# A change to a kernel

A Trainium2 kernel in raw Bass. Each change is traced through the code before it is run; then its result is given, and at the end why.

## The inputs

From the reference program:

~~~python
D_MODEL = 1024
BATCH = 1
SEQ = 512
DEPTH = 2
GRID_W = 64
CTX_LEN = 256
N_MIXERS = 2
EXPAND = 2
D_BRANCH = EXPAND * D_MODEL
FNET_GROUPS = 8
FNET_GROUP_DIM = D_BRANCH // FNET_GROUPS
RET_QK_DIM = 256
RET_HEADS = D_MODEL // RET_QK_DIM
RET_V_DIM = D_BRANCH // RET_HEADS
RET_CHUNK = 128
RET_IN_DIM = 2 * RET_HEADS * RET_QK_DIM + 2 * D_BRANCH
ROPE_BASE = 10000.0
EPS = 1e-6
N_FNET_LAYERS = (DEPTH + 1) // 2
N_RET_LAYERS = DEPTH // 2
kernel_name = 'hybrid_fnet_retention_dit_trunk'
_drawn_inputs = setup_inputs
def setup_inputs(seed: int = 0) -> dict:
    key = jax.random.key(seed)
    ks = jax.random.split(key, 16)
    f32 = jnp.float32
    nrm = lambda k, s: jax.random.normal(k, s, f32)
    return {
        'x': nrm(ks[0], (BATCH, SEQ, D_MODEL)),
        'c': nrm(ks[1], (BATCH, D_MODEL)),
        'ctx': nrm(ks[2], (BATCH, CTX_LEN, D_MODEL)),
        'c_ctx': nrm(ks[3], (D_MODEL,)),
        'norm_g': 1.0 + 0.02 * nrm(ks[4], (DEPTH, D_MODEL)),
        'ada_w': nrm(ks[5], (DEPTH, D_MODEL, 3 * D_MODEL)) * (0.5 * D_MODEL ** -0.5),
        'ada_b': 0.01 * nrm(ks[6], (DEPTH, 3 * D_MODEL)),
        'fnet_w_in': nrm(ks[7], (N_FNET_LAYERS, D_MODEL, 2 * D_BRANCH)) * D_MODEL ** -0.5,
        'fnet_w_out': nrm(ks[8], (N_FNET_LAYERS, D_BRANCH, D_MODEL)) * D_BRANCH ** -0.5,
        'ret_w_in': nrm(ks[9], (N_RET_LAYERS, D_MODEL, RET_IN_DIM)) * D_MODEL ** -0.5,
        'ret_w_out': nrm(ks[10], (N_RET_LAYERS, D_BRANCH, D_MODEL)) * D_BRANCH ** -0.5,
        'ret_decay': (-5.0 - jnp.arange(RET_HEADS, dtype=f32))[None, None, :]
                     + 0.1 * nrm(ks[11], (N_RET_LAYERS, 2, RET_HEADS)),
        'final_g': 1.0 + 0.02 * nrm(ks[12], (D_MODEL,)),
    }
def setup_inputs(seed=0):
    import zlib
    import numpy as np
    out = dict(_drawn_inputs(seed))
    spreads = {}
    factors = {'norm_g': 6.865, 'ada_b': 4.977, 'final_g': 2.888}
    for name, (base, spread) in spreads.items():
        noise = np.random.default_rng([zlib.crc32(name.encode()), seed]).standard_normal(out[name].shape)
        drawn = base * np.exp(spread * noise) if base else spread * noise
        out[name] = __import__('jax').numpy.asarray(drawn.astype(out[name].dtype))
    for name, factor in factors.items():
        out[name] = (out[name] * factor).astype(out[name].dtype)
    return out
~~~

## The kernel

This version passes the check below. Parts that the changes do not touch are left out, as marked.

~~~python
from contextlib import ExitStack
import numpy as np
import concourse.bass as bass
from concourse import mybir
F32 = mybir.dt.float32
F32R = mybir.dt.float32r
I32 = mybir.dt.int32
ALU = mybir.AluOpType
ACT = mybir.ActivationFunctionType
P = 128
D = 1024
KT = D // P
LAT, CTX = 512, 256
TOK = LAT + CTX
TT = TOK // P
DB = 2048
FT = DB // P
GROUPS, GDIM = 8, 256
HEADS, QK, DV = 4, 256, 512
GRID_W = 64
ROPE_BASE = 10000.0
EPS = 1e-6
HALF = LAT // 2 + 1
CHALF = CTX // 2 + 1
NF = HALF + CHALF
NB, CB = HALF + 1, CHALF + 1
FEAT_COLS = 2 * P + P + GROUPS
SLOT = 1024
SLOT_ADA0 = 0
SLOT_U = SLOT_ADA0 + 16
SLOT_Z = SLOT_U + 2 * GROUPS
Z_PER = 6
SLOT_OUT0 = SLOT_Z + Z_PER * GROUPS
SLOT_HEAD = SLOT_OUT0 + 2 * KT
HEAD_PER = 12
SLOT_OUT1 = SLOT_HEAD + HEAD_PER * HEADS
SLOTS = SLOT_OUT1 + 2 * KT
RAW_BUFS = 3
EARLY = 4
CHUNKS = EARLY + GROUPS
START = "PPPPPPPPDPPPDDDD"
DVE_SHIFT = 5
WARM = 64
DOTS = 4 * GROUPS
RING_OUT0, RING_HEAD, RING_OUT1 = SLOT_OUT0 - DOTS, SLOT_HEAD - DOTS, SLOT_OUT1 - DOTS
RING_END = SLOTS - DOTS
V_BANK = (0, 2, 3, 4, 5, 1)
POOL_TILES = (3, 2)
DONE0 = 4
SPLIT0 = 6
PHASES = {
    "start": (0, 3, 0, (0, 0, 0)),
    "u": (SLOT_U, 3, 1, (2, 1, 1)),
    "z": (SLOT_Z, 3, 2, (7, 7, 6)),
    "out0": (SLOT_OUT0, 2, 0, (23, 23, 22)),
    "head": (SLOT_HEAD, 3, 2, (31, 31, 22)),
    "out1": (SLOT_OUT1, 2, 0, (47, 47, 38)),
}
def raw_at(phase, n):
    _, bufs, first, before = PHASES[phase]
    buf = (n + first) % bufs
    return buf, 16 * (before[buf] + n // bufs + 1)
def raw_step(phase, per_iteration):
    return 16 * (per_iteration // PHASES[phase][1])
def dft_tables():
    p = np.arange(P)[:, None, None]
    def phase(tiles, cols, n):
        rows = p + P * np.arange(tiles)[None, :, None]
        return 2 * np.pi * ((rows * np.asarray(cols)[None, None, :]) % n) / n
    k = np.arange(P)
    sign = np.cos(np.pi * k)[:, None]
    feat = np.concatenate([np.cos(phase(1, k, GDIM))[:, 0], np.sin(phase(1, k, GDIM))[:, 0],
# ... lines 73 to 104 left out
def build(nc, x_lat, x_ctx, x_rows, small_in, cond_in, decay_in, stream, tables_in, middle_in,
          middle_w_in, rope_in, out):
    ctx = ExitStack()
    with ctx:
        def sb(name, shape, dt=F32):
            return ctx.enter_context(nc.sbuf_tensor(name, shape, dt))
        def sem(name):
            return ctx.enter_context(nc.semaphore(name))
# ... lines 113 to 123 left out
        row_mod = sb("row_mod", [P, DVE_SHIFT, 2])
        mod0 = sb("mod0", [P, 16, 2])
# ... lines 126 to 135 left out
        banks = ctx.enter_context(nc.psum_tensor("banks", [P, 8 * 512], F32))
        def bank(b, n=512, off=0, parts=P):
            return banks[0:parts, 512 * b + off:512 * b + off + n]
# ... lines 139 to 162 left out
        x_tok = gate[:, 0:TT * D].rearrange("p (t n) -> p t n", t=TT)
# ... lines 164 to 195 left out
        tok_ss, tok_rstd = dist[:, TOK:TOK + TT], dist[:, TOK + 8:TOK + 8 + TT]
# ... lines 197 to 200 left out
        ada_home = {3: fold[:, 0, :], 4: fold[:, 1, :], 5: gate[:, 11 * D:12 * D], 6: x_tok[:, 0, :],
                    7: x_tok[:, 2, :], 8: x_tok[:, 1, :], 10: x_tok[:, 3, :], 11: folded[:, 0, :],
                    12: folded[:, 1, :], 13: x_tok[:, 4, :], 14: folded[:, 2, :], 15: x_tok[:, 5, :]}
# ... lines 204 to 225 left out
        p_s = [take(2, LAT), take(2, LAT)]
        assert at[0] <= WREG
        turn = [xc[:, 512 * i:512 * (i + 1)] for i in range(4)]
        dexp = xc[:, 0:896]
        strip_lat = gate[:, TAIL:TAIL + 896]
        strip_ctx = gate[:, TAIL + 896:TAIL + 1536]
        p_f = gate[:, TAIL + 2560:TAIL + 3584].rearrange("p (b n) -> p b n", b=2)
        head_rstd = gate[:, TAIL + 3584:TAIL + 4096]
        g_norm = [small[:, 16:24], small[:, 24:32]]
        g_final = small[:, 32:40]
        bias0, bias1 = small[:, 40:64], small[:, 64:88]
        log_g = dk[:, 9, :]
        s_small, s_decay, s_feat = sem("small_in"), sem("decay_in"), sem("feat_in")
        s_tok = sem("token_tables_in")
        s_x = [sem(f"x_tokens_in{i}") for i in range(TT)]
        s_raw = [sem(f"raw_in{i}") for i in range(RAW_BUFS)]
        s_ada = {t: sem(f"ada_in{t}") for t in range(SLOT_U) if t not in (0, 1, 2, 9)}
        s_xt, s_rope, s_out = sem("x_columns_in"), sem("rope_in"), sem("out_stored")
        s_xl2, s_xc2 = sem("xl_again"), sem("xc_again")
        s_row = sem("nyq_row_in")
        ones_set, ident_set = sem("ones_set"), sem("ident_set")
        eps_set = sem("eps_set")
        hi_done, split_done, slot_done = sem("hi_done"), sem("split_done"), sem("slot_done")
        csf_done = sem("csf_done")
        tab_hi, tab_lo = sem("table_hi_done"), sem("table_lo_done")
# ... lines 251 to 256 stand in the diff
        mid_s_hi, mid_s_lo = sem("middle_s_hi"), sem("middle_s_lo")
        sum_done, diff_done = sem("fold_sum_done"), sem("fold_diff_done")
        u_hi_done, u_lo_done, f_done = sem("u_hi_done"), sem("u_lo_done"), sem("features_done")
        tok_sq, tok_root, tok_rstd_done = sem("tok_sq_done"), sem("tok_root_done"), sem("tok_rstd")
        xs_hi, xs_lo = sem("x_hi_done"), sem("x_lo_done")
        dft_done = sem("dft_done")
        s_cond, cond_rows_done = sem("cond_rows_in"), sem("cond_rows_done")
        dot_done, mod_zero = sem("dot_done"), sem("mod_zeroed")
        mods, shift_done = sem("mods_done"), sem("shift_done")
        hf_hi, hf_lo = sem("h_transform_hi"), sem("h_transform_lo")
        diag_done, rstd_row_mm, rstd_row = sem("diag_done"), sem("rstd_row_mm"), sem("rstd_row")
        x_normed, h_made = sem("x_normed"), sem("h_made")
        hhi_done, hlo_done = sem("h_hi_done"), sem("h_lo_done")
        q_copied, ds_done = sem("q_copied"), sem("ds_done")
        nyq_vec = sem("nyq_vec")
        z_done, gated = sem("z_done"), sem("gated")
        ghi, glo = sem("g_hi_done"), sem("g_lo_done")
        x1_done, sq_done, acc_done = sem("x1_done"), sem("sq_done"), sem("acc_done")
        scaled, sum_sq_done = sem("x_scaled"), sem("sum_sq_done")
        root_done, rstd_done = sem("root_done"), sem("rstd_done")
        spread_done, rows_spread = sem("spread_done"), sem("rows_spread")
        last_half, end_root = sem("last_tile_half"), sem("end_root")
        last_lat, lat_spread, lat_rows = sem("last_tile_latents"), sem("lat_spread"), sem("lat_rows")
        x2_half, sq_half, acc_half = sem("x2_half"), sem("sq_half"), sem("acc_half")
        t_vec, t_pool = sem("t_vec"), sem("t_pool")
        vec_gated = sem("o_gated_by_vector")
        warm, pool_step = sem("root_table_loaded"), sem("gpsimd_step")
        step, rest_done, ln_done = sem("vector_step"), sem("rest_done"), sem("ln_done")
# ... lines 285 to 293 left out
        oroot, orstd, onorm, ogated = (sem("o_root_done"), sem("o_rstd_done"), sem("o_norm_done"),
                                       sem("o_gated"))
        gained, out_vec, out_pool = sem("gained"), sem("out_vec"), sem("out_pool")
        block = ctx.enter_context(nc.Block())
        @block.sync
        def _(sp):
            def load(phase, n, t):
                bufs = PHASES[phase][1]
                buf = raw_at(phase, n)[0]
                sp.wait_ge(split_done, 2 * t + (2 - 2 * bufs + SPLIT0))
                sp.dma_start(raw[:, buf, :], stream[t]).then_inc(s_raw[buf], 16)
            sp.dma_start(small[:, :], small_in).then_inc(s_small, 16)
            def used(t):
                if START[t] == "P":
                    sp.wait_ge(ada_used, START[:t].count("P") + 1)
                else:
                    sp.wait_ge(early_dot, 2 * START[:t].count("D") + 2)
            def load_start(t):
                home_free = {6: (pair_done, 2), 7: (pair_done, 4), 8: (xs_lo, 2), 9: (ada_used, 1),
                             10: (xs_lo, 4), 11: (xs_lo, 1), 12: (xs_lo, 3), 13: (pair_done, 6),
                             14: (xs_lo, 5), 15: (xs_lo, 6)}
                if t in home_free:
                    sp.wait_ge(*home_free[t])
                dst, landed, _ = ada_slot(t)
                sp.dma_start(dst, stream[t]).then_inc(landed, 16)
# ... lines 319 to 335 stand in the diff
            sp.dma_start(mid_rows_f[0:GROUPS, :, :],
                         middle_in.rearrange("r (g n) -> r g n", g=GROUPS)).then_inc(s_mid, 16)
            sp.dma_start(mid_w_f, middle_w_in.rearrange("p (k g) -> p k g", k=KT)).then_inc(s_mid, 16)
            for n in range(RAW_BUFS):
                used((1, 2, 9)[n])
                load("u", n, SLOT_U + n)
            for n in range(RAW_BUFS, 2 * GROUPS):
                load("u", n, SLOT_U + n)
            with sp.Fori(0, GROUPS) as j:
                for n in range(Z_PER):
                    load("z", n, Z_PER * j + (SLOT_Z + n))
            with sp.Fori(0, KT) as j:
                for n in range(2):
                    load("out0", n, 2 * j + (SLOT_OUT0 + n))
            with sp.Fori(0, HEADS) as h:
                for n in range(HEAD_PER):
                    load("head", n, HEAD_PER * h + (SLOT_HEAD + n))
            with sp.Fori(0, KT) as j:
                for n in range(2):
                    load("out1", n, 2 * j + (SLOT_OUT1 + n))
            for h, own in enumerate(POOL_TILES):
                c = slice(LAT // 2 * h, LAT // 2 * (h + 1))
                for a, b in ((own, 6), (6, KT)):
                    sp.wait_ge(out_vec, (KT - POOL_TILES[0]) * h + b - own)
                    sp.dma_start(out[a:b].rearrange("m p t -> p m t")[:, :, c],
# ... lines 361 to 367 left out
        def _(pool):
# ... lines 369 to 373 left out
            def decay_first():
# ... lines 375 to 377 left out
                ts(d[0], d[0], -126.0, 0.0, ALU.max, ALU.add)
# ... lines 379 to 381 left out
                ts(d[1], d[1], 127.0, 8388608.0, ALU.add, ALU.mult)
# ... lines 383 to 387 left out
                ts(d[3], d[2], coef[10], coef[9], ALU.mult, ALU.add)
                for i in range(8, -1, -1):
                    tt(d[3], d[3], d[2], ALU.mult)
                    ts(d[3], d[3], 1.0, coef[i], ALU.mult, ALU.add)
                tt(d[3], d[3], dki[:, :].bitcast(F32), ALU.mult)
                ts(d[4], d[3], -1.0, 2.0, ALU.mult, ALU.add)
                pool.tensor_scalar(d[7], d[3], -1.0, 1.0, ALU.mult, ALU.add).then_inc(rest_done, 1)
            def decay_second():
# ... lines 396 to 401 left out
                ts(d[6], d[5], 1.0 / 13, 1.0 / 11, ALU.mult, ALU.add)
                for i in (9, 7, 5, 3, 1):
                    tt(d[6], d[6], d[5], ALU.mult)
                    ts(d[6], d[6], 1.0, 1.0 / i, ALU.mult, ALU.add)
                tt(d[6], d[6], d[4], ALU.mult)
                ts(d[6], d[6], -2.0, 0.0, ALU.mult, ALU.add)
                pool.wait_ge(ln_done, 1)
                ts(d[5], d[3], 0.25, 0.0, ALU.is_gt, ALU.add)
                tt(d[7], d[7], d[6], ALU.subtract)
                tt(d[7], d[7], d[5], ALU.mult)
                tt(log_g, d[7], d[6], ALU.add)
                ts(dk[:, 8, :], log_g, -1.0, 0.0, ALU.mult, ALU.add)
# ... lines 414 to 421 left out
            def fold_sum(n):
# ... lines 423 to 426 left out
                pool.tensor_tensor(fold[:, n % 2, 0:512], raw[:, buf, 0:512], raw[:, buf, 512:1024],
                                   ALU.add).then_inc(sum_done, 1)
# ... lines 429 to 432 left out
            pool.wait_ge(ada_used, 5)
# ... lines 434 to 439 left out
            pool.wait_ge(early_dot, 2 * DVE_SHIFT)
# ... lines 441 to 449 left out
            for k in range(KT):
                pool.tensor_tensor(tmp_t[:, k, :], tmp_t[:, k, :], rstd0, ALU.mult).then_inc(x_normed, 1)
                pool.wait_ge(x_normed, k + 1)
                for v, (a, b) in enumerate(((0, LAT), (LAT, TOK))):
                    pool.tensor_scalar(tmp_t[:, k, a:b], tmp_t[:, k, a:b], amul[:, 0, k, v:v + 1],
                                       mod0[:, k, v:v + 1], ALU.mult, ALU.add).then_inc(h_made, 1)
# ... lines 456 to 499 left out
            def norm_head(h):
                for i in range(1, 4):
# ... lines 502 to 504 left out
                    pool.tensor_tensor(head_rstd, head_rstd, p_f[:, i % 2, :],
                                       ALU.add).then_inc(oacc, 1)
# ... lines 507 to 512 left out
            def head(h, first):
                if not first:
                    norm_head(h - 1)
                def sums(n):
# ... lines 517 to 519 left out
                    pool.tensor_tensor(turn[2], turn[2], turn[3], ALU.add).then_inc(summed, 1)
# ... lines 521 to 533 left out
            for h in range(2):
                c = slice(LAT // 2 * h, LAT // 2 * (h + 1))
# ... lines 536 to 541 left out
        def _(act):
            def hi(phase, n, r, i=0, per=0, halves=(0, 1)):
                buf, landed = raw_at(phase, n)
                act.wait_ge(s_raw[buf], raw_step(phase, per) * i + landed if per else landed)
                for a in halves:
                    c = slice(a * SLOT // 2, (a + 1) * SLOT // 2)
                    act.wait_ge(slot_done, 2 * r + (a + 1 - 4 + DONE0))
                    act.activation(ring[:, n % 2, 0, c], raw[:, buf, c], ACT.Copy).then_inc(hi_done, 1)
            def fold_hi(n):
                t = SLOT_U + n
                for a in range(2):
                    c = slice(a * SLOT // 2, (a + 1) * SLOT // 2)
                    act.wait_ge((sum_done, diff_done)[a], n + 1)
                    act.wait_ge(slot_done, 2 * t + (a + 1 - 4 + DONE0))
                    act.activation(ring[:, n % 2, 0, c], fold[:, n % 2, c], ACT.Copy).then_inc(hi_done, 1)
            act.wait_ge(s_small, 16)
            act.activation(csf[:, :], small[:, 0:16], ACT.Silu).then_inc(csf_done, 1)
            act.wait_ge(csf_done, 1)
            act.wait_ge(eps_set, 1)
            act.activation(small[:, 0:1], eps[:, :], ACT.Sqrt).then_inc(warm, 1)
            act.sem_inc(hi_done, 2 * SLOT_U)
            def x_root(t):
                act.wait_ge(s_x[t], 16)
                act.activation(squares, x_tok[:, t, :], ACT.Square,
                               accum_out=tok_ss[:, t:t + 1]).then_inc(tok_sq, 1)
                act.wait_ge(tok_sq, t + 1)
                act.activation(tok_rstd[:, t:t + 1], tok_ss[:, t:t + 1], ACT.Sqrt, scale=1.0 / D,
                               bias=eps[:, :]).then_inc(tok_root, 1)
            def x_hi(i):
                for half, src in ((0, folded[:, i, :]), (1, x_tok[:, 2 * i + 1, :])):
                    act.wait_ge(pair_done, 2 * i + half + 1)
# ... lines 573 to 581 stand in the diff
            x_root(4)
            x_root(5)
            act.wait_ge(tok_rstd_done, 5)
            act.activation(x_tok[:, 4, :], x_tok[:, 4, :], ACT.Copy,
                           scale=tok_rstd[:, 4:5]).then_inc(xa_done, 1)
            x_hi(1)
            x_hi(2)
            act.wait_ge(s_tok, 16)
            for a, b in ((0, 2 * NB), (2 * NB, DFT_COLS)):
                act.activation(tables[0][:, a:b], xreg[:, FEAT_COLS + a:FEAT_COLS + b],
                               ACT.Copy).then_inc(tab_hi, 1)
            act.activation(odd_row, xreg[:, FEAT_COLS + DFT_COLS:TABLE_COLS], ACT.Copy).then_inc(tab_hi, 1)
            for v in range(2):
                act.wait_ge(s_cond, 32)
                act.activation(cond_rows[:, v, :], cond_rows[:, v, :], ACT.Silu).then_inc(cond_rows_done, 1)
            act.wait_ge(f_scaled, 2)
            for k in range(KT):
                act.wait_ge(dft_done, k + 1)
                b = 2 * (k % 3)
                src = banks[:, 512 * b:512 * b + 1024].rearrange("p (i n) -> p i n", i=2)
                for v, a, o, n in HF_PARTS:
                    act.activation(hf_pair[0][:, :, k, a:a + n], src[:, :, o:o + n], ACT.Copy,
                                   scale=fmul[:, k, v:v + 1]).then_inc(hf_hi, 1)
                if k == 2:
                    fold_hi(0)
            fold_hi(1)
            act.wait_ge(s_feat, 16)
            act.activation(feat[0], xreg[:, 0:FEAT_COLS], ACT.Copy).then_inc(feat_hi, 1)
            act.wait_ge(s_mid, 32)
            act.activation(mid_rows, mid_rows_f, ACT.Copy).then_inc(mid_hi, 1)
            act.activation(mid_w[0], mid_w_f, ACT.Copy).then_inc(mid_hi, 1)
            def u_hi(g):
# ... lines 614 to 616 left out
                for kind in range(2):
                    act.activation(u_s[g % 2][0][:, kind, :], bank(2 * (g % 2) + kind, NF),
                                   ACT.Copy).then_inc(u_hi_done, 1)
            def copy_q(g):
                act.wait_ge(f_done, g + 1)
                act.wait_ge(ds_done, 2 * g + 2)
                act.activation(q_f, bank(5, NF), ACT.Copy).then_inc(q_copied, 1)
# ... lines 624 to 626 left out
            for g in range(GROUPS):
# ... lines 628 to 637 left out
                if g == 0:
                    act.wait_ge(mid_mm, 1)
                    act.activation(mid_s[0][0:GROUPS, :], bank(7, NF, parts=GROUPS),
                                   ACT.Copy).then_inc(mid_s_hi, 1)
                    act.wait_ge(rstd_row_mm, 1)
                    act.activation(rstd0, banks[:, 4 * 512:4 * 512 + TOK], ACT.Copy).then_inc(rstd_row, 1)
            act.wait_ge(slot_done, 2 * SLOT_Z + DONE0)
            for k in range(KT):
                act.wait_ge(h_made, 2 * k + 2)
                act.activation(h_hi[:, k, :], tmp_t[:, k, :], ACT.Copy).then_inc(hhi_done, 1)
# ... lines 648 to 652 left out
            def g_hi(kk):
                act.wait_ge(gated, 8 * (kk // 2) + 8)
                act.activation(g0(kk, 0), gate0[:, gate0_at(kk), :], ACT.Copy).then_inc(ghi, 1)
            def gates(jj, q, split=None, first=False, last=False):
                j = 2 * jj + q
                if split is not None:
                    act.wait_ge(gated, 8 * split + 8)
                    for half in range(2):
                        act.activation(g0_hi_at(2 * split + half), one(gate0, 2 * split + half),
                                       ACT.Copy).then_inc(ghi, 1)
# ... lines 663 to 670 left out
                for half in range(2):
                    for a, b, src in ((0, LAT, bank(3 * q + half)),
                                      (LAT, TOK, bank(7 if first else 3 * q + 2, CTX, CTX * half))):
                        kk = 2 * j + half if split is not None else gate0_at(2 * j + half)
                        act.activation(one(gate0[:, :, a:b], kk), src, ACT.Silu).then_inc(z_done, 1)
# ... lines 676 to 690 left out
            def x1_part(m, q, v):
# ... lines 692 to 695 left out
                act.activation(one(tmp_t[:, :, a:b], m), one(x, m), ACT.Copy,
                               scale=one(amul[:, 1, :, v:v + 1], m)).then_inc(scaled, 1)
# ... lines 698 to 700 left out
            act.wait_ge(mods, 2)
# ... lines 702 to 715 left out
            act.activation(tok_rms, bank(0, 4), ACT.Sqrt, scale=1.0 / D,
# ... lines 717 to 719 left out
            act.activation(rstd_t[:, 0:LAT], bank(7), ACT.Copy).then_inc(rstd_done, 1)
# ... lines 721 to 727 left out
            for k in range(KT):
# ... lines 729 to 733 left out
                if k == KT - 2:
                    act.wait_ge(sum_sq_done, 2)
                    act.activation(rstd_t[:, LAT:TOK], bank(5, CTX), ACT.Sqrt, scale=1.0 / D,
# ... lines 737 to 744 left out
            def o_root(h):
                act.wait_ge(oss, h + 1)
                act.activation(head_rstd, bank(6), ACT.Sqrt, scale=1.0 / DV,
                               bias=eps[:, :]).then_inc(oroot, 1)
            def g1_hi(kk):
# ... lines 750 to 753 left out
                act.activation(g1(kk, 0), gate1[:, kk, :], ACT.Copy).then_inc(ghi, 1)
            def head(h, first=False, last=False):
# ... lines 756 to 760 left out
                def turned_hi(n, dst):
                    for i in range(2):
                        act.wait_ge(summed, 4 * h + 2 * n + i + 1)
                        act.activation(dst[:, i, 0:LAT], turn[2 * i],
                                       ACT.Copy).then_inc(qkhi, 1)
# ... lines 766 to 788 left out
                act.activation(k_s[0][:, 0, LAT:TOK], bank(3, CTX), ACT.Copy).then_inc(qkhi, 1)
                act.activation(k_s[0][:, 1, LAT:TOK], bank(5, CTX), ACT.Copy).then_inc(qkhi, 1)
# ... lines 791 to 802 left out
                for t in range(TT):
                    act.activation(v_s[0][:, t, :], bank(V_BANK[t]), ACT.Copy).then_inc(vhi, 1)
                if last:
                    act.wait_ge(ogated, 12)
                for t in range(TT):
# ... lines 808 to 813 left out
                    act.activation(p_s[0][:, t % 2, :], p_f[:, t % 2, :],
                                   ACT.Copy).then_inc(phi, 1)
# ... lines 816 to 849 left out
            for m in range(POOL_TILES[0]):
                act.activation(tmp_t[:, m, 0:LAT], x3[:, m, :], ACT.Copy,
                               scale=g_final[:, m:m + 1]).then_inc(gained, 1)
            act.activation(dk[:, 1, 0:1], eps[:, :], ACT.Sqrt).then_inc(warm, 1)
            act.wait_ge(acc_done, 7 + (2 * KT + 4))
            for h in range(2):
                c = slice(LAT // 2 * h, LAT // 2 * (h + 1))
# ... lines 857 to 859 left out
                src = bank(0, 2) if h == 0 else banks[:, 6 * 512:8 * 512].rearrange(
                    "p (b n) -> p b n", b=2)[:, :, 0]
                act.activation(tok_rms[:, 2 * h:2 * h + 2], src, ACT.Sqrt, scale=1.0 / D,
                               bias=eps[:, :]).then_inc(end_root, 1)
                act.wait_ge(rows_spread, 2 * h + 2)
                act.activation(rstd_t[:, c], bank(3 + 2 * h, LAT // 2), ACT.Copy).then_inc(rstd_done, 1)
            c = slice(LAT // 2, LAT)
# ... lines 867 to 870 left out
        def _(dve):
# ... lines 872 to 876 left out
            def lo(phase, n, r, halves=(0, 1)):
                buf = raw_at(phase, n)[0]
                for a in halves:
                    c = slice(a * SLOT // 2, (a + 1) * SLOT // 2)
# ... lines 881 to 890 left out
            def fold_lo(n):
                t = SLOT_U + n
                for a in range(2):
                    c = slice(a * SLOT // 2, (a + 1) * SLOT // 2)
# ... lines 895 to 901 left out
            def ada_dot(n, part, used, i=0, per=0):
                buf, landed = raw_at("z", n)
                dve.wait_ge(s_raw[buf], raw_step("z", per) * i + landed if per else landed)
                for v in range(2):
                    dve.wait_ge(split_done, 2 * used + (v + SPLIT0))
                    dve.tensor_tensor_reduce(out=dot_out, in0=raw[:, buf, :], in1=cond_rows[:, v, :],
                                             scale=1.0, scalar=0.0, op0=ALU.mult, op1=ALU.add,
                                             accum_out=dots[:, part, v:v + 1]).then_inc(split_done, 1)
            def keep_dots(c, used):
                dve.wait_ge(split_done, 2 * used + (2 + SPLIT0))
                dve.tensor_copy(mod_t[:, bass.ds(4 * c, 4), 0:4:2], dots[:, :, :]).then_inc(dot_done, 1)
                dve.wait_ge(dot_done, c - (EARLY - 1))
            def columns(mod, first, n, biases):
                link(dve.tensor_tensor(mod, mod_t[:, first:first + n, 0:4:2],
                                       mod_t[:, first:first + n, 1:4:2], ALU.add))
                for a, b, bias in biases:
                    add_bias(mod[:, a:b, :], mod[:, a:b, :], bias, b - a)
            def add_bias(mod, raw_mod, bias, n):
                link(dve.tensor_tensor(mod, raw_mod, bias.unsqueeze(2).to_broadcast([P, n, 2]), ALU.add))
            def multiplier(layer, scale):
                g = g_norm[layer].unsqueeze(2).to_broadcast([P, KT, 2])
                link(dve.tensor_scalar(scale, scale, 1.0, 0.0, ALU.add, ALU.add))
                dve.tensor_tensor(amul[:, layer, :, :], scale, g, ALU.mult).then_inc(mods, 1)
            dve.sem_inc(split_done, 2 * SLOT_U + SPLIT0)
            dve.sem_inc(ds_done, 2)
            dve.sem_inc(x1_done, 4)
            dve.sem_inc(acc_done, 3)
            dve.memset(eps[:, :], EPS).then_inc(eps_set, 1)
            dve.memset(mod_t[:, :, :], 0.0).then_inc(mod_zero, 1)
            def x_rstd(t):
                dve.wait_ge(tok_root, t + 1)
                dve.reciprocal(tok_rstd[:, t:t + 1], tok_rstd[:, t:t + 1]).then_inc(tok_rstd_done, 1)
            def x_fold(i):
                a, b = x_tok[:, 2 * i, :], x_tok[:, 2 * i + 1, :]
# ... lines 936 to 942 stand in the diff
                x_rstd(2 * i + 1)
                dve.wait_ge(tok_rstd_done, 2 * i + 2)
                dve.wait_ge(xa_done, i + 1)
                dve.scalar_tensor_tensor(out=folded[:, i, :], in0=b, scalar=r, in1=a, op0=ALU.mult,
                                         op1=ALU.add).then_inc(pair_done, 1)
                dve.wait_ge(pair_done, 2 * i + 1)
                dve.scalar_tensor_tensor(out=b, in0=b, scalar=r, in1=a, op0=ALU.mult,
                                         op1=ALU.subtract).then_inc(pair_done, 1)
            def x_lo(i):
                for half, src in ((0, folded[:, i, :]), (1, x_tok[:, 2 * i + 1, :])):
                    dve.wait_ge(xs_hi, 2 * i + half + 1)
                    dve.tensor_tensor(xs[2 * i + half][:, 1, :], src, f32(xs[2 * i + half][:, 0, :]),
                                      ALU.subtract).then_inc(xs_lo, 1)
            def early(t):
                src, s_landed, landed = ada_slot(t)
                d = START[:t].count("D")
                dve.wait_ge(s_landed, landed)
                dve.wait_ge(cond_rows_done, 2)
                for v in range(2):
                    dve.wait_ge(early_dot, 2 * d + v)
                    dve.tensor_tensor_reduce(out=dot_out, in0=src, in1=cond_rows[:, v, :],
                                             scale=1.0, scalar=0.0, op0=ALU.mult, op1=ALU.add,
                                             accum_out=row_mod[:, d, v:v + 1]).then_inc(early_dot, 1)
            x_fold(0)
            x_fold(1)
            x_rstd(4)
            x_lo(0)
            x_fold(2)
            x_lo(1)
            x_lo(2)
            for i, (a, b) in enumerate(((0, 2 * NB), (2 * NB, DFT_COLS))):
                dve.wait_ge(tab_hi, i + 1)
                dve.tensor_tensor(tables[1][:, a:b], xreg[:, FEAT_COLS + a:FEAT_COLS + b],
                                  f32(tables[0][:, a:b]), ALU.subtract).then_inc(tab_lo, 1)
            dve.wait_ge(ada_used, KT)
            def pe_columns(b):
                return bank(b).rearrange("p (j n) -> p j n", j=4)[:, :, 0:2]
            for i in range(2):
# ... lines 981 to 986 stand in the diff
                                  ALU.mult).then_inc(f_scaled, 1)
            dve.wait_ge(f_scaled, 2)
            def transform_lo(k):
                dve.wait_ge(hf_hi, 2 * k + 2)
                b = 2 * (k % 3)
                src = banks[:, 512 * b:512 * b + 1024].rearrange("p (i n) -> p i n", i=2)
                dve.tensor_copy(dc[:, k, :], src[:, 0, 0:NB + 1:NB]).then_inc(row_shift, 1)
                for v, a, o, n in HF_PARTS:
                    dve.scalar_tensor_tensor(out=hf_pair[1][:, :, k, a:a + n], in0=src[:, :, o:o + n],
                                             scalar=fmul[:, k, v:v + 1],
                                             in1=f32(hf_pair[0][:, :, k, a:a + n]), op0=ALU.mult,
                                             op1=ALU.subtract).then_inc(hf_lo, 1)
            def add_shift(a, b):
                ends = slice(0, HALF + 1, HALF)
                k = slice(a, b)
                dve.wait_ge(row_shift, b)
                link(dve.tensor_tensor(shift0[:, k, :], dc[:, k, :], fmul[:, k, :], ALU.mult))
                for v, tokens in ((0, LAT), (1, CTX)):
                    link(dve.scalar_tensor_tensor(out=shift0[:, k, v], in0=mod0[:, k, v],
                                                  scalar=float(np.sqrt(tokens)), in1=shift0[:, k, v],
                                                  op0=ALU.mult, op1=ALU.add))
                dve.wait_ge(hf_lo, 2 * b)
                link(dve.tensor_copy(hf[0][0][:, k, ends], shift0[:, k, :]))
                dve.tensor_tensor(hf[1][0][:, k, ends], shift0[:, k, :], f32(hf[0][0][:, k, ends]),
                                  ALU.subtract).then_inc(shift_done, 1)
            early(KT)
            for k in range(KT):
                transform_lo(k)
                if k < DVE_SHIFT - 1:
                    early(12 + k)
                if k == 4:
                    fold_lo(0)
                if k == 5:
# ... lines 1020 to 1027 stand in the diff
            dve.wait_ge(feat_hi, 1)
            dve.tensor_tensor(feat[1], xreg[:, 0:FEAT_COLS], f32(feat[0]), ALU.subtract).then_inc(feat_lo, 1)
            dve.wait_ge(mid_hi, 2)
            dve.tensor_tensor(mid_w[1], mid_w_f, f32(mid_w[0]), ALU.subtract).then_inc(mid_lo, 1)
            dve.wait_ge(rest_done, 1)
            dve.reciprocal(dk[:, 4, :], dk[:, 4, :]).then_inc(rest_done, 1)
            def u_lo(g):
                for kind in range(2):
                    dve.wait_ge(u_hi_done, 2 * g + kind + 1)
                    dve.tensor_tensor(u_s[g % 2][1][:, kind, :], bank(2 * (g % 2) + kind, NF),
                                      f32(u_s[g % 2][0][:, kind, :]),
                                      ALU.subtract).then_inc(u_lo_done, 1)
            def sum_diff(g):
                dve.wait_ge(q_copied, g + 1)
                if g == 5:
                    dve.wait_ge(split_done, 2 * SLOT_Z + SPLIT0)
                for i, op in enumerate((ALU.subtract, ALU.add)):
                    dve.tensor_tensor(y3[:, g, NF * i:NF * i + NF], bank(4, NF), q_f,
                                      op).then_inc(ds_done, 1)
            dve.wait_ge(ident_set, 2)
            for t, a, src in ((0, 0, ident[:, :]), (2, P, ident[:, :]), (1, 2 * P, ident[:, 0:1]),
                              (3, 2 * P + 1, ident[:, P - 1::-1]), (1, 3 * P + 1, ident[:, P - 1:0:-1]),
                              (4, LAT, ident[:, :]), (5, LAT + P, ident[:, 0:1]),
                              (5, LAT + P + 1, ident[:, P - 1:0:-1])):
                dve.tensor_scalar(diag[:, a:a + src.shape[1]], src, tok_rstd[:, t:t + 1], None,
                                  ALU.mult).then_inc(diag_done, 1)
# ... lines 1054 to 1080 left out
            def gates(jj, q, split=None, first=False, last=False):
                j = 2 * jj + q
                if first:
                    dve.wait_ge(early_dot, 2 * DVE_SHIFT)
# ... lines 1085 to 1126 left out
            columns(mod1[:, :, :], 16, 4 * KT, ((0, KT, bias0[:, 16:24]), (KT, 4 * KT, bias1)))
# ... lines 1128 to 1136 left out
            def x1_tile(m, banks_lc, used):
                dve.wait_ge(slot_done, 2 * used + (2 + DONE0))
                for v, x in enumerate((x3, xc3)):
                    dve.scalar_tensor_tensor(out=one(x, m), in0=banks_lc[v],
                                             scalar=one(mod1[:, :, v:v + 1], m), in1=one(x, m),
                                             op0=ALU.mult, op1=ALU.add).then_inc(x1_done, 1)
            def x1_square(m, q, v):
# ... lines 1144 to 1146 left out
                dve.tensor_tensor(acc_t[:, a:b], acc_t[:, a:b], sq_t[:, q, a:b],
                                  ALU.add).then_inc(acc_done, 1)
# ... lines 1149 to 1166 left out
            def last_x1(v):
                x, src = ((x3, bank(5)), (xc3, bank(6, CTX)))[v]
                dve.scalar_tensor_tensor(out=x[:, KT - 1, :], in0=src, scalar=mod1[:, KT - 1, v:v + 1],
                                         in1=x[:, KT - 1, :], op0=ALU.mult,
                                         op1=ALU.add).then_inc(x1_done, 1)
# ... lines 1172 to 1177 left out
            dve.tensor_tensor(spread, ident[:, :].unsqueeze(1).to_broadcast([P, 4, P]),
                              tok_rms.unsqueeze(2).to_broadcast([P, 4, P]),
# ... lines 1180 to 1187 left out
            def h1_low(k, v, a, b):
                dve.wait_ge(hhi_done, KT * (v + 1) + k + 1)
                dve.scalar_tensor_tensor(out=h_lo[:, k, a:b], in0=tmp_t[:, k, a:b],
                                         scalar=mod1[:, 8 + k, v:v + 1], in1=f32(h_hi[:, k, a:b]),
                                         op0=ALU.add, op1=ALU.subtract).then_inc(hlo_done, 1)
# ... lines 1193 to 1225 left out
            def head(h, first=False, last=False):
# ... lines 1227 to 1232 left out
                def turns(n, a, b):
                    for dst, src, w in ((0, a, cos_t), (1, b, sin_t), (2, a, sin_t), (3, b, cos_t)):
                        dve.tensor_tensor(turn[dst], bank(src), w, ALU.mult).then_inc(turned, 1)
                def part_lo(n, dst, src):
                    dve.wait_ge(qkhi, 6 * h + n)
                    dve.tensor_tensor(dst[1], src, f32(dst[0]), ALU.subtract).then_inc(qklo, 1)
# ... lines 1239 to 1270 left out
                dve.tensor_scalar(strip_ctx, dist[:, 0:640], float(LAT), lf, ALU.add,
                                  ALU.mult).then_inc(expo_done, 1)
                dve.tensor_scalar(dexp[:, 0:640], dist[:, 0:640], float(LAT - TOK), nlb, ALU.add,
# ... lines 1274 to 1276 left out
                dve.tensor_tensor(strip_ctx, strip_ctx, dexp[:, 0:640],
                                  ALU.add).then_inc(strip_done, 1)
# ... lines 1279 to 1282 left out
                dve.tensor_tensor(strip_lat, strip_lat, dexp, ALU.add).then_inc(expo_done, 1)
                used(8)
                dve.wait_ge(exp_done, 3 * h + 3)
                dve.scalar_tensor_tensor(out=strip_lat, in0=dist[:, 0:896], scalar=0.0, in1=strip_lat,
                                         op0=ALU.is_equal, op1=ALU.add).then_inc(strip_done, 1)
# ... lines 1288 to 1338 left out
            def x2_tile(m, b, used):
                dve.wait_ge(slot_done, 2 * used + (2 + DONE0))
                dve.scalar_tensor_tensor(out=one(x3, m), in0=bank(b),
                                         scalar=one(mod1[:, :, 0:1], m + 24), in1=one(x3, m),
                                         op0=ALU.mult, op1=ALU.add).then_inc(x1_done, 1)
            def x2_squares(m, q):
                dve.wait_ge(sq_done, m + (2 * KT + 1))
                dve.wait_ge(acc_done, m + (2 * KT + 5))
                dve.tensor_tensor(acc_t[:, 0:LAT], acc_t[:, 0:LAT], sq_t[:, q, 0:LAT],
                                  ALU.add).then_inc(acc_done, 1)
# ... lines 1349 to 1362 left out
            def half(h):
                return slice(LAT // 2 * h, LAT // 2 * (h + 1))
            def last_x2(h):
                c = half(h)
                dve.scalar_tensor_tensor(out=x3[:, KT - 1, c], in0=bank((6, 4)[h], LAT // 2),
                                         scalar=mod1[:, 24 + KT - 1, 0:1], in1=x3[:, KT - 1, c],
                                         op0=ALU.mult, op1=ALU.add).then_inc(x2_half, 1)
            def token_rstd(h):
# ... lines 1371 to 1373 left out
                dve.tensor_tensor(spread[:, 2 * h:2 * h + 2, :],
                                  ident[:, :].unsqueeze(1).to_broadcast([P, 2, P]),
                                  r.unsqueeze(2).to_broadcast([P, 2, P]),
# ... lines 1377 to 1387 left out
            dve.tensor_tensor(acc_t[:, half(0)], acc_t[:, half(0)], sq_t[:, 1, half(0)],
                              ALU.add).then_inc(acc_half, 1)
# ... lines 1390 to 1402 left out
        def _(pe):
# ... lines 1404 to 1439 left out
            def ada_tile(t, o):
                src, s_landed, landed = ada_slot(t)
                pe.wait_ge(s_landed, landed)
                for k in range(KT):
                    last = pe.matmul(o, src[:, P * k:P * k + P],
                                     csf[:, k:2 * KT:KT].unsqueeze(1).to_broadcast([P, WARM, 2]),
                                     start=k == 0, stop=k == KT - 1)
                last.then_inc(ada_used, 1)
            def transform(k):
                if k >= 3:
                    pe.wait_ge(hf_lo, 2 * (k - 2))
                b = 2 * (k % 3)
                def x_part(i):
                    if k == 0:
                        pe.wait_ge(xs_lo, i + 1)
                    return tuple(xs[i][:, part, P * k:P * k + P] for part in range(2))
                def table(tab, kind, t):
                    return tab[0][kind][:, t, :], tab[1][kind][:, t, :]
                def odd(i, o):
                    for part in range(2):
                        pe.matmul(o, xs[i][:, part, P * k:P * k + P], odd_row[:, 0:o.shape[1]],
                                  start=False, stop=False)
                mm3(bank(b, NB), x_part(0), table(lat_tab, 0, 0), True, False)
                mm3(bank(b + 1, NB), x_part(1), table(lat_tab, 1, 0), True, False)
                odd(1, bank(b, NB))
                mm3(bank(b, NB), x_part(2), table(lat_tab, 0, 1), False, True)
                mm3(bank(b + 1, NB), x_part(3), table(lat_tab, 1, 1), False, True)
                mm3(bank(b + 1, CB, NB), x_part(5), table(ctx_tab, 1, 0), True, True)
                x = x_part(4)
                w = table(ctx_tab, 0, 0)
                pe.matmul(bank(b, CB, NB), x[0], w[0], start=True, stop=False)
                odd(5, bank(b, CB, NB))
                pe.matmul(bank(b, CB, NB), x[0], w[1], start=False, stop=False)
                last = pe.matmul(bank(b, CB, NB), x[1], w[0], start=False, stop=True)
                last.then_inc(dft_done, 1)
            pe.sem_inc(slot_done, 2 * SLOT_U + DONE0)
# ... lines 1476 to 1489 stand in the diff
                for s in range(2):
                    if g == 0:
                        pe.wait_ge(shift_done, s + 1)
                    for kind in range(2):
                        split(SLOT_U + 2 * g + s, kind)
                        for k in range(4 * s, 4 * s + 4):
                            last = mm3(bank(2 * (g % 2) + kind, NF),
                                       part_of(s, 512 * kind + P * (k % 4)),
                                       (hf[0][kind][:, k, :], hf[1][kind][:, k, :]),
                                       k == 0, k == KT - 1)
                        last.then_inc(slot_done, 1)
            def middle_columns():
                pe.wait_ge(mid_lo, 1)
                for k in range(KT):
                    last = mm3(bank(7, NF, parts=GROUPS), (mid_w[0][:, k, :], mid_w[1][:, k, :]),
                               (hf[0][0][:, k, :], hf[1][0][:, k, :]), k == 0, k == KT - 1)
                last.then_inc(mid_mm, 1)
            def features(g):
                pe.wait_ge(u_lo_done, 2 * g + 2)
                pe.wait_ge(ds_done, 2 * g + 2)
                cos_u = u_s[g % 2][0][:, 0, :], u_s[g % 2][1][:, 0, :]
                sin_u = u_s[g % 2][0][:, 1, :], u_s[g % 2][1][:, 1, :]
                mm3(bank(4, NF), (feat[0][:, 0:P], feat[1][:, 0:P]), cos_u, True, False)
                for part in range(2):
                    pe.matmul(bank(4, NF), mid_rows[:, g, :], mid_s[part], start=False, stop=part == 1)
# ... lines 1515 to 1718 left out
            for h, o in enumerate((bank(6, LAT // 2), bank(4, LAT // 2))):
                for kk in range(FT):
                    if h == 0 and kk % 4 == 0:
                        split(t + kk // 8, kk // 4 % 2)
                    c = slice(LAT // 2 * h, LAT // 2 * (h + 1))
# ... lines 1724 to 1754 left out
def weight_stream(ada_w, fnet_in, fnet_out, ret_in, ret_out):
# ... lines 1756 to 1769 left out
    for t in range(len(START)):
        j = t if t < KT else DVE_SHIFT + START[KT:t].count("P") if START[t] == "P" else START[:t].count("D")
        cols = (D if t < KT else 0) + P * j + i
        slots.append(mtile(ada_w[0], cols) if START[t] == "P" else ada_w[0][:, cols].T)
# ... lines 1774 to 1844 left out
~~~

## The check

Each version is built for the chip and then run in the instruction-level simulator with its race detector on. The run must end, and the outputs must be finite and agree with the reference within bounds. A version can fail by a data race, a semaphore race, a deadlock, NaN or inf, wrong values, a read of memory that it has not written, or a refusal by the build. The simulator fills memory that was never written with NaN and refuses most reads of bytes that still belong to an earlier tile.

## Change 1, to the kernel above

~~~diff
--- before.py
+++ after.py
@@ -251,6 +251,7 @@
         feat_hi, feat_lo = sem("feat_hi_done"), sem("feat_lo_done")
         ada_used, early_dot, row_shift = sem("ada_slot_used"), sem("early_dot_done"), sem("row_shift")
         f_scaled = sem("transform_factor")
+        shift_read = sem("first_shift_read")
         xa_done, pair_done = sem("x_half_scaled"), sem("x_folded")
         s_mid, mid_zero = sem("middle_in"), sem("middle_zeroed")
         mid_hi, mid_lo, mid_mm = sem("middle_w_hi"), sem("middle_w_lo"), sem("middle_mm")
@@ -319,17 +320,19 @@
             def load_x(t):
                 sp.dma_start(x_tok[:, t, :], x_rows[t]).then_inc(s_x[t], 16)
             sp.dma_start(dk[:, 0, :], decay_in.partition_broadcast(P)).then_inc(s_decay, 16)
+            load_start(0)
             for i in range(3):
                 load_x(2 * i)
                 load_x(2 * i + 1)
-                load_start(i)
+                if i < 2:
+                    load_start(i + 1)
             sp.dma_start(xreg[:, FEAT_COLS:TABLE_COLS],
                          tables_in[:, FEAT_COLS:TABLE_COLS]).then_inc(s_tok, 16)
-            for t in range(3, 9):
+            for t in (3, 4, 5, 6, 7, 9, 8):
                 load_start(t)
             for v in range(2):
                 sp.dma_start(cond_rows[:, v, :], cond_in[v].partition_broadcast(P)).then_inc(s_cond, 16)
-            for t in (9, 11, 12, 10, 13, 14, 15):
+            for t in (11, 12, 10, 13, 14, 15):
                 load_start(t)
             sp.dma_start(xreg[:, 0:FEAT_COLS], tables_in[:, 0:FEAT_COLS]).then_inc(s_feat, 16)
             sp.wait_ge(mid_zero, 1)
@@ -573,9 +576,6 @@
                     act.activation(xs[2 * i + half][:, 0, :], src, ACT.Copy).then_inc(xs_hi, 1)
             x_root(0)
             x_root(1)
-            act.wait_ge(tok_rstd_done, 1)
-            act.activation(x_tok[:, 0, :], x_tok[:, 0, :], ACT.Copy,
-                           scale=tok_rstd[:, 0:1]).then_inc(xa_done, 1)
             x_root(2)
             x_root(3)
             x_hi(0)
@@ -936,7 +936,6 @@
                 r = tok_rstd[:, 2 * i + 1:2 * i + 2]
                 if i < 2:
                     x_rstd(2 * i)
-                if i == 1:
                     dve.wait_ge(tok_rstd_done, 2 * i + 1)
                     dve.tensor_scalar(a, a, tok_rstd[:, 2 * i:2 * i + 1], None,
                                       ALU.mult).then_inc(xa_done, 1)
@@ -981,6 +980,10 @@
                 add_bias(mod0[:, KT + 4 * i:KT + 4 * i + 4, :], pe_columns(7 - i),
                          bias0[:, KT + 4 * i:KT + 4 * i + 4], 4)
             multiplier(0, mod0[:, KT:2 * KT, :])
+            dve.wait_ge(ada_used, KT + 1)
+            dve.tensor_tensor(mod0[:, DVE_SHIFT, :], bank(4, 2),
+                              bias0[:, DVE_SHIFT:DVE_SHIFT + 1].to_broadcast([P, 2]),
+                              ALU.add).then_inc(shift_read, 1)
             dve.wait_ge(mods, 1)
             for v, tokens in ((0, LAT), (1, CTX)):
                 dve.tensor_scalar(fmul[:, :, v], amul[:, 0, :, v], float(tokens ** -0.5), None,
@@ -1020,8 +1023,9 @@
                     dve.wait_ge(early_dot, 2 * DVE_SHIFT)
                     add_bias(mod0[:, 0:DVE_SHIFT, :], row_mod[:, :, :], bias0[:, 0:DVE_SHIFT], DVE_SHIFT)
                     dve.wait_ge(ada_used, 2 * KT - DVE_SHIFT)
-                    add_bias(mod0[:, DVE_SHIFT:KT, :], pe_columns(7)[:, 0:KT - DVE_SHIFT, :],
-                             bias0[:, DVE_SHIFT:KT], KT - DVE_SHIFT)
+                    dve.wait_ge(shift_read, 1)
+                    add_bias(mod0[:, DVE_SHIFT + 1:KT, :], pe_columns(7)[:, 0:KT - DVE_SHIFT - 1, :],
+                             bias0[:, DVE_SHIFT + 1:KT], KT - DVE_SHIFT - 1)
                     add_shift(0, KT // 2)
             add_shift(KT // 2, KT)
             fold_lo(1)
@@ -1476,14 +1480,17 @@
             pe.wait_ge(csf_done, 1)
             for j in range(KT):
                 ada_tile(j, bank(7 - j // 4, 2 * WARM, 2 * WARM * (j % 4)))
+            ada_tile(KT + 1, bank(4, 2 * WARM))
             pe.wait_ge(tab_lo, 2)
             pe.wait_ge(tab_hi, 3)
             for k in range(KT):
+                if k == 2:
+                    pe.wait_ge(shift_read, 1)
                 transform(k)
-                if k < KT - DVE_SHIFT:
-                    if k == 0:
+                if 1 <= k < KT - DVE_SHIFT:
+                    if k == 1:
                         pe.wait_ge(mods, 1)
-                    ada_tile(KT + 1 + k, bank(7, 2 * WARM, 2 * WARM * k))
+                    ada_tile(KT + 1 + k, bank(7, 2 * WARM, 2 * WARM * (k - 1)))
             def project_u(g):
                 if g >= 2:
                     pe.wait_ge(u_lo_done, 2 * g - 2)
~~~

### Trace

1. The diff, hunk by hunk.
- New semaphore `shift_read`.
- Sync: tile 0 is loaded ahead of the x tiles and tiles 1 and 2 between them. Tile 9 moves ahead of tile 8 and of the two `cond_rows` loads.
- Scalar: the in-place scale of `x_tok[:, 0, :]` and its `xa_done` increment are removed.
- Vector `x_fold`: the scale guarded by `i == 1` now runs for i = 0 and 1.
- Vector: new `tensor_tensor` from `bank(4, 2)` into `mod0[:, 5, :]`.
- Vector at k == 5: the bank 7 read shrinks to two columns, 6 and 7, with a wait on `shift_read`.
- PE: tile 9 goes to bank 4 before the transforms. Tiles 10 and 11 go to bank 7 at positions 0 and 1. The `mods` wait moves to k = 1, and a `shift_read` wait stands before transform(2).

2. Load of tile 0. Tile 0 has no entry in `home_free` or `ada_home`, so it needed no wait before either. The count `(2, 1, 1)` in the "u" phase says that buffer 0 sees two loads before `u`, tiles 0 and 9, and buffers 1 and 2 one each. `ada_slot` itself is left out. Earlier issue adds no new overlap, since no wait separated it from the rest of the start.

3. Load of tile 9. It waits `(ada_used, 1)`. The first increment comes from `ada_tile(0)`, which waited on tile 0's arrival, so the two DMAs on `s_raw[0]` are not in flight together. Can Sync now block the loads behind it? PE reaches tile 0 with only `csf_done`, which needs `s_small`, issued first. Tiles 6 and 7 ahead of it wait `pair_done` 2 and 4, which need x tiles 0 to 3, already issued. Tile 8 waits `xs_lo` 2, which needs only x data. The `cond_rows` loads follow; nothing earlier on Scalar or Vector waits on them. Later, `used(9)` asks for START[:9].count("P") + 1 = 9, which is still tile 9's own increment, because the PE order of tiles stays 0..7, 9, 10, 11. The next use of buffer 0 expects 16·3 = 48, which still matches.

4. `x_fold(0)` by hand. `x_rstd(0)` waits `tok_root` 1 and increments `tok_rstd_done` to 1. The Vector engine waits for 1 before reading `tok_rstd[:, 0:1]` as a pointer scalar. The Trainium skill's Vector engine page says such a same-engine scalar is read stale without a semaphore; here the wait is present. The scale writes `x_tok[:, 0, :]`. Scalar's Square read it, but `tok_sq` 1 precedes the Sqrt that gives `tok_root` 1, so the read is over. Then `x_rstd(1)`, wait `tok_rstd_done` 2, wait `xa_done` 1, and the two pair operations.

5. `xa_done` counts. i = 0 waits 1, i = 1 waits 2, i = 2 waits 3. Could Scalar's tile 4 increment arrive early and satisfy 1 or 2? It waits `tok_rstd_done` 5. `x_rstd(4)` is issued after `x_fold(1)`, whose `xa_done` 2 wait has passed by then. So 1 and 2 come only from Vector, and 3 only from Scalar.

6. What went with the removed Scalar block was a wait on `tok_rstd_done` 1. The next Scalar work is `x_root(2)`, which waits `s_x[2]`, reads x tile 2, and rewrites `squares`; the previous Square is finished through `tok_sq` 2. The placement of `squares` is left out, but in the old order too `x_root(2)` could run beside the rest of `x_fold(0)`. `x_hi(0)` still waits `pair_done`. Tile 6 overwrites `x_tok[:, 0, :]` at `pair_done` 2, which Vector reaches after the scale completed and after both reads of `a`.

7. PE banks. `ada_tile(j)` for j = 0..3 writes bank 7 and for 4..7 bank 6. Tile 9 writes bank 4, columns 0 to 127, with start at k = 0. transform(0) uses banks 0 and 1, transform(1) banks 2 and 3, transform(2) banks 4 and 5. Vector's read of bank 4 waits `ada_used` 9. Can a PE write to bank 4 meet that read? PE waits `shift_read` 1 before transform(2), and the increment sits on the reading instruction. This closes the bank conflict as well as the overwrite.

8. Bank 7 reuse. Previously tile 9 wrote position 0 after `mods` 1. Now the first write to bank 7 is tile 10 after transform(1), again after `mods` 1; nothing between touches bank 7. `mods` 1 is incremented by `multiplier`, issued after the linked reads of both banks. With KT − DVE_SHIFT = 3, trips k = 1 and 2 write tile 10 at offset 0 and tile 11 at offset 128; k = 3 writes none. Tile 11's start clears the bank's bits but not tile 10's data, and tile 10 has finished accumulating.

9. Values. In `weight_stream`, t = 9 gives j = 5 + START[8:9].count("P") = 5; t = 10 gives 6, t = 11 gives 7. Column 5 takes bank 4's first pair plus `bias0[:, 5:6]`. Columns 6 and 7 take `pe_columns(7)[:, 0:2, :]` with `bias0[:, 6:8]`, shape [P, 2, 2]. `ada_used` 11 is the total of 8 + 3. All eight columns are written: 0–4, 5, 6–7.

10. Operands of the new add: out [P, 2] in SBUF, one PSUM input [P, 2], and a [P, 1] slice broadcast to [P, 2]. One PSUM input is legal by the Trainium skill's PSUM page. `bias0` has landed: `csf_done` follows `s_small`, and `ada_used` follows `csf_done`. The operation does not use `link`, so the `step` count is untouched.

11. Reads of `mod0[:, 5, :]`. `add_shift(4, 8)` reads it after Vector's own wait on `shift_read` 1. Gpsimd's reader is guarded in lines left out, but `rstd0` comes from `rstd_row`, behind a PE product of `diag`, which Vector makes after that wait.

12. Is there a cycle? Vector waits `ada_used` 9 before `f_scaled`. PE issues tile 9 straight after tile 7, with no wait except arrival, and arrival depends on `ada_used` 1 and `pair_done` 4. Vector finished the `pair_done` work earlier. PE's waits for `mods` and `shift_read` both come from Vector work before `f_scaled`. Tile 10 needs `xs_lo` 4, which Vector completed already. No wait points back.

13. Weighing. Nothing in the printed lines leads to a fault. One extra semaphore is small against the 256 on the core, of which some are reserved, though some of the kernel's are declared in hidden lines. The riskiest new access is Vector's read of bank 4 against transform(2), closed by `pe.wait_ge(shift_read, 1)` at k == 2; the new same-engine scale is closed by its `tok_rstd_done` wait. The forecast is a pass.

Verdict before the run: it passes the check (chance of passing: 93 in 100).

### Result

The version passed the check.

## Why change 1 passed

A near version failed with a data race:

~~~text
PsumBankConflict: PSUM bank conflict (core 0): DVE READ(banks) and the earlier PE WRITE(banks) both use PSUM bank 6, partitions 0-31, and nothing orders them: the earlier instruction is PE instruction #72 and engine DVE is only synchronized with PE instructions through #64.
Prior Instruction I-4437 :  PE Matmult out=[dt.float32@banks_set+3240:[[4096, 128], [1, 84]]] in=[dt.float32@csf_set+7:[[16, 128], [0, 42], [8, 2]], dt.float32@raw_set+896:[[3072, 128], [1, 128]]] start_tensor_calc=False stop_tensor_calc=True tile_size=(128, 128) tile_position=(0, 0)  update:S[ada_slot_used]++1
[cut]
~~~

From that version to this one (the hunks that bear on the fault; 2 others are left out):

~~~diff
--- before.py
+++ after.py
@@ -41,6 +41,5 @@
 START = "PPPPPPPPDPPPDDDD"
 DVE_SHIFT = 5
-WARM = 42
-PER_BANK = 6
+WARM = 64
 DOTS = 4 * GROUPS
 RING_OUT0, RING_HEAD, RING_OUT1 = SLOT_OUT0 - DOTS, SLOT_HEAD - DOTS, SLOT_OUT1 - DOTS
@@ -975,10 +975,14 @@
                                   f32(tables[0][:, a:b]), ALU.subtract).then_inc(tab_lo, 1)
             dve.wait_ge(ada_used, KT)
-            def pe_columns(b, n):
-                return bank(b, 2 * WARM * PER_BANK).rearrange("p (j n) -> p j n", j=PER_BANK)[:, n, 0:2]
-            for a, b, src in ((0, PER_BANK, pe_columns(7, slice(0, PER_BANK))),
-                              (PER_BANK, KT, pe_columns(6, slice(0, KT - PER_BANK)))):
-                add_bias(mod0[:, KT + a:KT + b, :], src, bias0[:, KT + a:KT + b], b - a)
+            def pe_columns(b):
+                return bank(b).rearrange("p (j n) -> p j n", j=4)[:, :, 0:2]
+            for i in range(2):
+                add_bias(mod0[:, KT + 4 * i:KT + 4 * i + 4, :], pe_columns(7 - i),
+                         bias0[:, KT + 4 * i:KT + 4 * i + 4], 4)
             multiplier(0, mod0[:, KT:2 * KT, :])
+            dve.wait_ge(ada_used, KT + 1)
+            dve.tensor_tensor(mod0[:, DVE_SHIFT, :], bank(4, 2),
+                              bias0[:, DVE_SHIFT:DVE_SHIFT + 1].to_broadcast([P, 2]),
+                              ALU.add).then_inc(shift_read, 1)
             dve.wait_ge(mods, 1)
             for v, tokens in ((0, LAT), (1, CTX)):
@@ -1475,15 +1479,17 @@
             pe.sem_inc(slot_done, 2 * SLOT_U + DONE0)
             pe.wait_ge(csf_done, 1)
-            def ada_bank(j):
-                return bank(7 - j // PER_BANK, 2 * WARM, 2 * WARM * (j % PER_BANK))
             for j in range(KT):
-                ada_tile(j, ada_bank(j))
-            ada_tile(KT + 1, ada_bank(KT))
+                ada_tile(j, bank(7 - j // 4, 2 * WARM, 2 * WARM * (j % 4)))
+            ada_tile(KT + 1, bank(4, 2 * WARM))
             pe.wait_ge(tab_lo, 2)
             pe.wait_ge(tab_hi, 3)
             for k in range(KT):
+                if k == 2:
+                    pe.wait_ge(shift_read, 1)
                 transform(k)
                 if 1 <= k < KT - DVE_SHIFT:
-                    ada_tile(KT + 1 + k, ada_bank(KT + k))
+                    if k == 1:
+                        pe.wait_ge(mods, 1)
+                    ada_tile(KT + 1 + k, bank(7, 2 * WARM, 2 * WARM * (k - 1)))
             def project_u(g):
                 if g >= 2:
~~~

The riskiest spot is tile 9, whose product PE now issues straight after tile 7 with no wait on Vector, while Vector reads the finished columns after only `dve.wait_ge(ada_used, KT)`. That wait covers eight tiles, 8·8 = 64 PE matmuls.

In the near version `ada_bank(KT)` gives bank 7 − 8//6 = 6 at offset 84·2 = 168. The message's +3240 is 6·512 + 168, and PE #72 is tile 9's last matmul (9·8). Vector is synchronized only through #64. The message names only a read of bank 6, by a Vector engine synchronized no further than that `ada_used` wait; in the printed lines that read is `pe_columns(6, slice(0, KT - PER_BANK))`. Different columns do not help: the message reports the conflict by bank and partitions, and the Trainium skill's PSUM page gives the bank × quadrant rule and a hardware error for such overlap.

The passing version keeps banks 7 and 6 for tiles 0 to 7 and writes tile 9 to `bank(4, 2 * WARM)`. Vector reads bank 4 only after `dve.wait_ge(ada_used, KT + 1)`. PE enters transform(2), on banks 4 and 5, only after `pe.wait_ge(shift_read, 1)`, and returns to bank 7 only after `pe.wait_ge(mods, 1)`. In the starting kernel that `mods` wait stood ahead of tile 9 itself.

The trace in hindsight. The forecast was right. Step 7 decided it, with step 8 for bank 7: recounted, tiles 0–3 use bank 7, 4–7 bank 6, tile 9 bank 4, and transforms 0 to 2 use banks 0 to 5. `ada_used` reaches 9 after tile 9 and 11 after tile 11.

Step 11 rested partly on left-out lines for Gpsimd's wait before it reads `mod0`; steps 2 and 6 left `ada_slot` and the placement of `squares` unseen. The pass settles these for the simulator only. The hazard of tile 9 sharing a bank with unread columns was closed by bank number in step 7 without being named as the main risk.

To carry over. When a PE write is moved ahead of a wait on the reader, work out its PSUM bank and compare it with every bank that the other engine reads under a semaphore value reached before that write; disjoint columns of one bank do not separate them.
